# A change to a kernel

A Trainium2 kernel in Tile. Each change is traced through the code before it is run; then its result is given, and at the end why.

## The inputs

From the reference program:

~~~python
D_MODEL = 1024
BATCH = 1
SEQ = 512
DEPTH = 1
POOL_WIDTH = D_MODEL // 2
POOL_GROUPS = 4
POOL_GROUP_WIDTH = POOL_WIDTH // POOL_GROUPS
POOL_WINDOWS = (2, 4, 8, 16)
CONV_WIDTH = D_MODEL // 2
CONV_KERNEL = 31
N_BRANCHES = 2
IN_WIDTH = POOL_WIDTH + 2 * CONV_WIDTH + N_BRANCHES * D_MODEL
PEER_HEADS = 8
PEER_KEY_DIM = 256
PEER_HALF_DIM = PEER_KEY_DIM // 2
N_KEYS = 128
N_EXPERTS = N_KEYS * N_KEYS
PEER_TOPK_HALF = 16
PEER_TOPK = 16
PEER_CHUNK = 128
N_MOD = 6
EPS = 1e-6
HEAD_DIM = 64
N_DIFF_HEADS = (D_MODEL // 2) // (2 * HEAD_DIM)
N_DIL_HEADS = (D_MODEL // 2) // HEAD_DIM
DIFF_WIDTH = N_DIFF_HEADS * 2 * HEAD_DIM
DIL_WIDTH = N_DIL_HEADS * HEAD_DIM
MIX_WIDTH = DIFF_WIDTH + DIL_WIDTH
D_FF = 256 * ((8 * D_MODEL // 3 + 255) // 256)
DILATED_CONFIGS = ((128, 1), (512, 4), (2048, 16))
NUM_BUCKETS = 32
MAX_DISTANCE = 2048
N_BIAS_COLS = 2 * N_DIFF_HEADS + N_DIL_HEADS
Q_BLOCK = 128
_drawn_inputs = setup_inputs
def setup_inputs(seed=0):
    out = dict(first_inputs(seed))
    for name, value in second_inputs(seed + 1).items():
        if name != "x":
            out[name + "_2"] = value
    return out
def setup_inputs(seed=0):
    import zlib
    import numpy as np
    out = dict(_drawn_inputs(seed))
    spreads = {}
    factors = {'ada_b': 4.127,
     'norm1_g': 4.018,
     'b_in': 8.0,
     'pool_scale': 5.26,
     'dw_bias': 21.537,
     'conv_ln_g': 13.855,
     'conv_ln_b': 60.373,
     'norm2_g': 10.03,
     'lambda_q1_2': 2.762,
     'lambda_k2_2': 7.878,
     'ffn2_norm_2': 3.183}
    for name, (base, spread) in spreads.items():
        noise = np.random.default_rng([zlib.crc32(name.encode()), seed]).standard_normal(out[name].shape)
        drawn = base * np.exp(spread * noise) if base else spread * noise
        out[name] = __import__('jax').numpy.asarray(drawn.astype(out[name].dtype))
    for name, factor in factors.items():
        out[name] = (out[name] * factor).astype(out[name].dtype)
    return out
~~~

## The kernel

This version passes the check below. Parts that the changes do not touch are left out, as marked.

~~~python
import math
import numpy as np
import concourse.bass as bass
from concourse import mybir
F32 = mybir.dt.float32
F32R = mybir.dt.float32r
BF16 = mybir.dt.bfloat16
I32 = mybir.dt.int32
U32 = mybir.dt.uint32
AF = mybir.ActivationFunctionType
ALU = mybir.AluOpType
AX = mybir.AxisListType
PSUM = bass.MemoryType.PSUM
DRAM = bass.MemoryType.DRAM
S = 512
D = 1024
P = 128
DC = D // P
FF = 2816
FC = FF // P
EPS = 1e-6
TD = 384
NH = 8
NE = 128
TB = 8
OB = 3
NTAP = 7
WINDOWS = (8, 15, 16, 17)
TG = 32
GI = 4
IB = 16
BPICK, BDRAIN = 1, 2
BRIDGE = 2
MASK = -1.0e30
CROWS, _o = [], 0
for _a, _k in ((0, 1), (1, 1), (2, 1), (3, 1), (4, 1), (5, 3), (8, 8)):
    CROWS.append((_a, _k, 16 // (_a + 1), _o))
    _o += _k * (16 // (_a + 1))
NCAND = _o
STARTS = [o + i * w for _, k, w, o in CROWS for i in range(k)]
VCOLS = {}
_n = 0
for _name, _w in (("norm1_g", 8), ("norm2_g", 8), ("final_g", 8), ("ffn1_norm_2", 8), ("mix_norm_2", 8),
                  ("ffn2_norm_2", 8), ("final_norm_2", 8), ("b_in", 28), ("pool_scale", 4), ("dw_bias", 4),
                  ("conv_ln_g", 4), ("conv_ln_b", 4), ("ada_b", 48), ("subln_gain_2", 1), ("dw_kernel", 124)):
    VCOLS[_name] = (_n, _w)
    _n += _w
VW = _n
def body(nc, tc, A, out, stop=None):
    from contextlib import ExitStack
    top = ExitStack()
    pool = lambda stack, name, bufs=1, **kw: stack.enter_context(
        tc.tile_pool(name=name, bufs=bufs, reuse_waits="tile", **kw))
    sqb = 2
    const = pool(top, "const")
    tmps = []
    def tmp_in(stack):
        tmps.append(pool(stack, "tmp", 2))
    class _Tmp:
        def tile(self, *a, **k):
            return tmps[-1].tile(*a, **k)
    tmp = _Tmp()
    xpool = pool(top, "xres")
    dram = pool(top, "scr", space=DRAM)
    ident = const.tile([P, P], F32, name="ident")
    ones = const.tile([P, P], F32, name="ones")
    vec = const.tile([P, VW], F32, name="vec")
    iotaf = const.tile([P, P], F32, name="iotaf")
    iotab = const.tile([P, 16], BF16, name="iotab")
    startf = const.tile([P, 32], F32, name="startf")
    starts = const.tile([P, 32], BF16, name="starts")
    eps2 = const.tile([P, 2], F32, name="eps2")
    epst = eps2[:, 0:1]
    nc.vector.memset(ones, 1.0)
    nc.vector.memset(epst, EPS)
    def col(name, c):
        o, w = VCOLS[name]
        return vec[:, o + c:o + c + 1]
    def split(hi, lo, src, lo_eng=None):
        nc.scalar.copy(hi, src)
        (lo_eng or nc.vector).tensor_sub(lo, src, hi.bitcast(F32))
    def mm3(ps, whi, wlo, ahi, alo, first, last):
        nc.tensor.matmul(ps, whi, ahi, start=first, stop=False)
        nc.tensor.matmul(ps, whi, alo, start=False, stop=False)
        nc.tensor.matmul(ps, wlo, ahi, start=False, stop=last)
    class Lin:
        def __init__(self, stack, wbufs=4, sbufs=3, psum=None, lo_engs=(None,)):
            self.lo_engs = list(lo_engs)
            self.w = pool(stack, "wraw", wbufs)
            self.s = pool(stack, "wsp", sbufs)
            self.p = psum
        def bank(self):
            return self.p.tile([P, S], F32, tag="mm", name="mm")
        def raw(self, src, kc):
            raw = self.w.tile([P, 4, 256], F32, tag="raw", name="raw")
            nc.sync.dma_start(raw[:, :kc], src)
            return raw
        def weights(self, src, kc):
            return self.split(self.raw(src, kc), kc)
        def split(self, raw, kc):
            hi = self.s.tile([P, 4, 256], F32R, tag="whi", name="whi")
            lo = self.s.tile([P, 4, 256], F32R, tag="wlo", name="wlo")
            eng = self.lo_engs[0]
            self.lo_engs = self.lo_engs[1:] + [eng]
            split(hi[:, :kc], lo[:, :kc], raw[:, :kc], eng)
            return hi, lo
        def product(self, w_ap, KC, acts, mg, k_first=0):
            ps = [self.bank() for _ in range(2)]
            for k0 in range(k_first, k_first + KC, 4):
                kc = min(4, k_first + KC - k0)
                hi, lo = self.weights(w_ap[mg, :, k0 * 256:(k0 + kc) * 256].rearrange("p (k n) -> p k n", n=256), kc)
                for k in range(kc):
                    ah, al = acts(k0 + k)
                    for j in range(2):
                        mm3(ps[j], hi[:, k, j * P:(j + 1) * P], lo[:, k, j * P:(j + 1) * P], ah, al,
                            k0 + k == k_first, k0 + k == k_first + KC - 1)
            return ps
        def __call__(self, w_ap, KC, acts, mgs, evac, k_first=0):
            for mg in mgs:
                for j, ps in enumerate(self.product(w_ap, KC, acts, mg, k_first)):
                    evac(mg * 2 + j, ps)
    def fsum(ps, chunks):
        for n, c in enumerate(chunks):
            nc.tensor.matmul(ps, ones, c, start=n == 0, stop=n == len(chunks) - 1)
        return ps
    class Sum2:
        def __init__(self, n, direct=2, eng=None):
            self.n, self.direct, self.got, self.acc, self.parts = n, direct, 0, None, []
            self.eng = eng or nc.gpsimd
        def add(self, x, scale=1.0):
            k = self.got
            self.got += 1
            t = tmp.tile([P, S], F32, tag="sq", name="sq", bufs=sqb)
            nc.scalar.activation(t, x, AF.Square, scale=scale)
            if k >= self.n - self.direct:
                self.parts.append(t)
            elif self.acc is None:
                self.acc = t
            else:
                self.eng.tensor_add(self.acc, self.acc, t)
        def total(self, bank):
            return fsum(bank, ([self.acc] if self.acc is not None else []) + self.parts)
        def rstd(self, bank, width, r=None):
            ps = self.total(bank)
            sd = tmp.tile([P, S], F32, tag="sd", name="sd", bufs=1)
            nc.scalar.activation(sd, ps, AF.Sqrt, bias=epst, scale=1.0 / width)
            if r is None:
                r = tmp.tile([P, S], F32, tag="rstd", name="rstd", bufs=1)
            nc.vector.reciprocal(r, sd)
            return r
    def shift_split(hi, lo, v, shift):
        nc.scalar.activation(hi, v, AF.Identity, bias=shift)
        nc.vector.scalar_tensor_tensor(lo, v, shift, hi.bitcast(F32), op0=ALU.add, op1=ALU.subtract)
    def pair(pl, name, c, bufs=1):
        return (pl.tile([P, S], F32R, tag=f"{name}h{c}", name=f"{name}h{c}", bufs=bufs),
                pl.tile([P, S], F32R, tag=f"{name}l{c}", name=f"{name}l{c}", bufs=bufs))
    def gains(pl, g):
        o = []
        for c in range(DC):
            hl = pair(pl, "g", c)
            nc.scalar.mul(hl[0], X[c], g(c))
            nc.vector.scalar_tensor_tensor(hl[1], X[c], g(c), hl[0].bitcast(F32), op0=ALU.mult, op1=ALU.subtract)
            o.append(hl)
        return o
    st1 = ExitStack()
    tmp_in(st1)
    adap = pool(st1, "ada", 2)
    X = [xpool.tile([P, S], F32, name=f"x{c}") for c in range(DC)]
    cb = adap.tile([P, D], F32, name="cb", bufs=1)
    adaw = {}
    mod = const.tile([P, 48], F32, name="mod")
    gs1 = const.tile([P, 8], F32, name="gs1")
    gs2 = const.tile([P, 8], F32, name="gs2")
    o_ab, o_n1, o_n2 = (VCOLS[n][0] for n in ("ada_b", "norm1_g", "norm2_g"))
    def ada_load(j, t=None):
        adaw[j] = b2.tile([P, D], F32, tag="adat", name="adat", bufs=2) if t is None else t
        nc.sync.dma_start(adaw[j], A["ada_w"][j])
    def ada(j):
        if j not in adaw:
            ada_load(j)
        t = adaw.pop(j)
        nc.vector.tensor_tensor_reduce(out=t, in0=t, in1=cb, scale=1.0, scalar=0.0, op0=ALU.mult, op1=ALU.add,
                                       accum_out=mod[:, j:j + 1])
    pmm = pool(st1, "pmm", 8, space=PSUM)
    lin = Lin(st1, psum=pmm)
# ... lines 186 to 188 left out
    PAD = 30
    sgl = [b1.tile([P, S], F32, tag=f"yc{c}", name=f"sgl{c}") for c in range(4)]
    glu = [b1.tile([P, PAD + S], F32, tag=f"glu{c}", name=f"glu{c}") for c in range(4)]
    pch = [b1.tile([P, 16 + S], F32, tag=f"pch{c}", name=f"pch{c}") for c in range(4)]
    sg2 = [b1.tile([P, 2 * S], F32, name=f"sg{c}") for c in range(8)]
# ... lines 194 to 197 left out
    def ev_in(m, ps):
        if 8 <= m < 12:
            nc.scalar.activation(sgl[m - 8], ps, AF.Sigmoid, bias=col("b_in", m))
        elif 4 <= m < 8:
            nc.vector.scalar_tensor_tensor(glu[m - 4][:, PAD:], ps, col("b_in", m), sgl[m - 4], op0=ALU.add,
                                           op1=ALU.mult)
        elif m < 4:
            nc.scalar.activation(pch[m][:, 16:], ps, AF.Identity, bias=col("b_in", m))
        else:
            nc.scalar.activation(sg[m - 12], ps, AF.Sigmoid, bias=col("b_in", m))
    raws, whl = {}, {}
    def load(k):
        for n, j in enumerate((8 + k, k)):
            if j not in adaw:
                ada_load(j, sg2[2 * (k % 3) + n])
        raws[k] = lin.raw(A["w_in"][2:6, :, k * 256:(k + 1) * 256].rearrange("m p n -> p m n"), 4)
    def weights(k):
        whl[k] = lin.split(raws.pop(k), 4)
    def shift_gain(k):
        ada(k)
        nc.vector.tensor_add(mod[:, k:k + 9:8], mod[:, k:k + 9:8], vec[:, o_ab + k:o_ab + k + 9:8])
        nc.vector.scalar_tensor_tensor(gs1[:, k:k + 1], mod[:, 8 + k:9 + k], 1.0, vec[:, o_n1 + k:o_n1 + k + 1],
                                       op0=ALU.add, op1=ALU.mult)
# ... lines 221 to 224 left out
    for c in range(DC):
        (nc.scalar if c % 2 else nc.sync).dma_start(X[c], A["xT"][:, c * S:(c + 1) * S])
    nc.gpsimd.iota(iotaf, pattern=[[1, P]], base=0, channel_multiplier=0,
                   allow_small_or_imprecise_dtypes=True)
    nc.gpsimd.iota(iotab, pattern=[[1, 16]], base=0, channel_multiplier=0, allow_small_or_imprecise_dtypes=True)
    ada_load(8, sg2[0])
    load(0)
    load(1)
    invc = b1.tile([P, 4, 16], F32, name="invc")
    nc.scalar.activation(cb[0:1], cb[0:1], AF.Silu)
    cps = [lin.bank() for _ in range(2)]
    for n in range(2):
        nc.tensor.matmul(cps[n], ones[0:1], cb[0:1, n * S:(n + 1) * S], start=True, stop=True)
    nc.scalar.copy(cb[:, :S], cps[0])
    nc.vector.tensor_copy(cb[:, S:], cps[1])
    sq = sgl + sg[12:]
    ps = lin.bank()
    for c in range(DC):
        nc.scalar.activation(sq[c], X[c], AF.Square)
        if c in (4, 5, 6):
            nc.vector.tensor_add(sq[3], sq[3], sq[c])
    for n, c in enumerate((0, 1, 2, 3, 7)):
        nc.tensor.matmul(ps, ones, sq[c], start=n == 0, stop=n == 4)
    ada(8)
    nc.scalar.activation(eps2[:, 1:2], cb[:, 0:1], AF.Sqrt, bias=epst, scale=0.0)
    sd = tmp.tile([P, S], F32, tag="sd", name="sd", bufs=1)
    nc.scalar.activation(sd, ps, AF.Sqrt, bias=epst, scale=1.0 / D)
    nc.scalar.dma_start(startf, bass.AP(tensor=A["starts"].tensor, offset=A["starts"].offset, ap=[[0, P], [1, 32]]))
    nc.scalar.dma_start(invc.rearrange("p g t -> p (g t)"),
                      bass.AP(tensor=A["invc"].tensor, offset=A["invc"].offset, ap=[[0, P], [1, 64]]))
    r1 = tmp.tile([P, S], F32, tag="rstd", name="rstd", bufs=1)
    nc.vector.reciprocal(r1, sd)
    shift_gain(0)
    first = [lin.bank() for _ in range(8)]
    H = []
    for k in range(DC):
        if k + 2 < DC:
            load(k + 2)
        h = tmp.tile([P, S], F32, tag="ht", name="ht", bufs=2)
# ... lines 264 to 275 left out
        for w, x in ((hi, hl[0]), (hi, hl[1]), (lo, hl[0])):
            for m in range(8):
                j = m % 2 * P
                nc.tensor.matmul(first[m], w[:, m // 2, j:j + P], x, start=k == 0 and w is hi and x is hl[0],
                                 stop=k == DC - 1 and w is lo)
    o_dw = VCOLS["dw_kernel"][0]
    dw = lambda c, j: vec[:, o_dw + c * 31 + j:o_dw + c * 31 + j + 1]
    ycv = [None] * 4
    def tap(c, j):
        if j == 0:
            ycv[c] = b1.tile([P, S], F32, tag=f"yc{c}", name=f"ycv{c}")
            nc.vector.tensor_scalar(ycv[c], glu[c][:, 0:S], dw(c, 0), col("dw_bias", c), op0=ALU.mult, op1=ALU.add)
        else:
            nc.vector.scalar_tensor_tensor(ycv[c], glu[c][:, j:j + S], dw(c, j), ycv[c], op0=ALU.mult, op1=ALU.add)
    taps = [(c, j) for j in range(31) for c in range(4)]
    rest = list(range(16, 48))
    order1 = [0, 1] + list(range(6, 14))
    PM = [None] * 4
    def window(c):
        cur = pch[c]
        for i in range(c + 1):
            nxt = b1.tile([P, 16 + S], F32, tag="pwin", name="pwin", bufs=2)
# ... lines 298 to 302 left out
        m_ = tmp.tile([P, S], F32, tag="ht", name="ht", bufs=2)
# ... lines 304 to 308 left out
        split(PM[c][0], PM[c][1], m_)
    steps = [(mg, k0) for mg in order1 for k0 in (0, 4)]
    raws, whl = {}, {}
    def w_load(i):
        if i < len(steps):
            mg, k0 = steps[i]
            raws[i] = lin.raw(A["w_in"][mg, :, k0 * 256:(k0 + 4) * 256].rearrange("p (k n) -> p k n", n=256), 4)
    def w_split(i):
        if i < len(steps):
            whl[i] = lin.split(raws.pop(i), 4)
    for i in range(4):
# ... lines 320 to 323 left out
    for c in range(4):
        ev_in(8 + c, first[4 + c])
        ev_in(4 + c, first[c])
    nc.sync.dma_start(ident, A["ident"])
    for i, (mg, k0) in enumerate(steps):
        w_load(i + 4)
        w_split(i + 2)
# ... lines 331 to 335 left out
        if k0 == 0:
            ps = [lin.bank() for _ in range(2)]
        hi, lo = whl.pop(i)
        for k in range(4):
# ... lines 340 to 342 left out
        if k0:
            for j in range(2):
                ev_in(mg * 2 + j, ps[j])
    for t in taps:
        tap(*t)
# ... lines 348 to 351 left out
    pw = b1.tile([P, 4, P], F32, name="pw")
    nc.sync.dma_start(pw.rearrange("p g n -> p (g n)"), A["pool_w"])
    pwh = b1.tile([P, 4, P], F32R, name="pwh")
    pwl = b1.tile([P, 4, P], F32R, name="pwl")
    split(pwh, pwl, pw)
    PG = []
    for c in range(4):
        ps = lin.bank()
        mm3(ps, pwh[:, c], pwl[:, c], PM[c][0], PM[c][1], True, True)
        hl = pair(b1, "pm", c)
        nc.scalar.mul(hl[0], ps, col("pool_scale", c))
        nc.vector.scalar_tensor_tensor(hl[1], ps, col("pool_scale", c), hl[0].bitcast(F32), op0=ALU.mult,
                                       op1=ALU.subtract)
        PG.append(hl)
    YP = sg[:DC]
    def ada_next(n):
        for _ in range(n):
            ada(rest.pop(0))
    def pool_up(mgs):
        lin(A["pool_up"], 4, lambda k: PG[k], mgs, lambda m, ps: nc.vector.tensor_mul(YP[m], ps, sg[m]))
    ps = fsum(lin.bank(), ycv)
    ql = Sum2(4, direct=4)
    for c in range(4):
        nc.vector.scalar_tensor_tensor(ycv[c], ps, -1.0 / 512, ycv[c], op0=ALU.mult, op1=ALU.add)
        ql.add(ycv[c])
    pool_up(range(2))
    rl = ql.rstd(lin.bank(), 512)
    CV = []
    for c in range(4):
        nc.vector.tensor_mul(ycv[c], ycv[c], rl)
        t = tmp.tile([P, S], F32, tag="ht", name="ht", bufs=2)
        nc.scalar.activation(t, ycv[c], AF.Silu, scale=col("conv_ln_g", c), bias=col("conv_ln_b", c))
        hl = (b1.tile([P, S], F32R, tag=f"glu{c}", name=f"cvh{c}"),
              b1.tile([P, S], F32R, tag=f"pch{c}", name=f"cvl{c}"))
        split(hl[0], hl[1], t)
        CV.append(hl)
    pool_up(range(2, 4))
    ada_next(8)
    MG = [pair(b2, "mg", c) for c in range(DC)]
    def ev_conv(m, ps):
        t = tmp.tile([P, S], F32, tag="ht", name="ht", bufs=2)
        nc.vector.tensor_mul(t, ps, sg[8 + m])
        nc.vector.tensor_add(YP[m], YP[m], t)
        split(MG[m][0], MG[m][1], YP[m])
    for mg in range(4):
        lin(A["conv_out"], 4, lambda k: CV[k], (mg,), ev_conv)
        ada_next(2)
    nc.vector.tensor_add(mod[:, 16:24], mod[:, 16:24], vec[:, o_ab + 16:o_ab + 24])
    q2 = Sum2(DC)
    def ev_out(m, ps):
        nc.vector.scalar_tensor_tensor(X[m], ps, mod[:, 16 + m:17 + m], X[m], op0=ALU.mult, op1=ALU.add)
        q2.add(X[m])
    for mg in range(4):
        lin(A["w_out"], DC, lambda k: MG[k], (mg,), ev_out)
        ada_next(4)
        if mg == 2:
            nc.vector.tensor_add(mod[:, 24:40], mod[:, 24:40], vec[:, o_ab + 24:o_ab + 40])
            nc.vector.scalar_tensor_tensor(gs2, mod[:, 32:40], 1.0, vec[:, o_n2:o_n2 + 8], op0=ALU.add, op1=ALU.mult)
    r2 = q2.rstd(lin.bank(), D, const.tile([P, S], F32, tag="r2", name="r2"))
    b2s.close()
    tmps.pop()
    st1.close()
    def dump(ts):
        for c in range(DC):
            nc.sync.dma_start(out[c * P:(c + 1) * P, :], ts[c])
        top.close()
    if stop == "x1":
        return dump(X)
    NT = S // P
    GT = TD // P
    NK = NH * 16
    HALF = NE // 2
    ep = ExitStack()
    h2p = pool(ep, "h2")
    up = ExitStack()
    upool = pool(up, "u", 2)
    pact = pool(up, "pact", 2, space=PSUM)
    R = lambda stack, name, bufs=1, **kw: pool(stack, name, bufs, side="right", **kw)
# ... lines 430 to 434 left out
    lin = Lin(wq, psum=pool(wq, "pmm", 4, space=PSUM), lo_engs=(nc.gpsimd,))
    qp = pool(wq, "qp", 3)
    keys = qp.tile([P, 2 * P], F32, name="keys", bufs=1)
    nc.sync.dma_start(keys, A["keys"])
    H2 = []
    h2t = h2p.tile([P, D], F32, name="h2t")
    for c in range(DC):
        h = tmp.tile([P, S], F32, tag="ht", name="ht", bufs=2)
        nc.vector.scalar_tensor_tensor(h, X[c], gs2[:, c:c + 1], r2, op0=ALU.mult, op1=ALU.mult)
        hl = pair(h2p, "h2", c)
        shift_split(hl[0], hl[1], h, mod[:, 24 + c:25 + c])
        H2.append(hl)
        nc.vector.tensor_scalar(h[:, TD:], h[:, TD:], mod[:, 24 + c:25 + c], None, op0=ALU.add)
        pt = psc.tile([P, P], F32, tag="aux", name="pt")
        nc.tensor.transpose(pt, h[:, TD:], ident)
        nc.scalar.copy(h2t[:, c * P:(c + 1) * P], pt)
    VV = vvp.tile([P, 2, NT, NH, 16], F32, name="VV")
    II = vvp.tile([P, 2, NT, NH, 16], U32, name="II")
    torder = [GT] + list(range(GT))
    LOWEST = -3.0e38
    def top16(pl, n, lists):
        reps = [pl.tile([P, n], F32, tag=f"rep{n}", name="rep", bufs=4) for _ in lists]
        for x, v, i in lists:
            nc.vector.max(out=v[:, :8], in_=x)
        for x, v, i in lists:
            nc.vector.max_index(out=i[:, :8], in_max=v[:, :8], in_values=x)
        for (x, v, i), r in zip(lists, reps):
            nc.vector.match_replace(out=r, in_to_replace=v[:, :8], in_values=x, imm_value=LOWEST)
        for (x, v, i), r in zip(lists, reps):
            nc.vector.max(out=v[:, 8:], in_=r)
        for (x, v, i), r in zip(lists, reps):
            nc.vector.max_index(out=i[:, 8:], in_max=v[:, 8:], in_values=r)
    def ev_q(m, ps):
        h, half = divmod(m, 2)
        q = qp.tile([P, S], F32, tag="q", name="q")
        nc.scalar.copy(q, ps)
        sp = psc.tile([P, NT, P], F32, tag="aux", name="sp")
        for t in range(NT):
            nc.tensor.matmul(sp[:, t, :], q[:, t * P:(t + 1) * P], keys[:, half * P:(half + 1) * P], start=True,
                             stop=True)
        sc = qp.tile([P, NT, P], F32, tag="scs", name="scs")
        nc.scalar.copy(sc, sp)
        top16(qp, P, [(sc[:, t, :], VV[:, half, t, h, :], II[:, half, t, h, :]) for t in torder])
    lin(A["w_query"], DC, lambda k: H2[k], range(8), ev_q)
    tmps.pop()
    wq.close()
    I1 = h2p.tile([P, NT, NK], F32, name="I1")
    I2 = h2p.tile([P, NT, NK], F32, name="I2")
    GA = h2p.tile([P, NT, NK], F32, name="GA")
    idx = h2p.tile([P, NK], I32, name="idx")
    act = h2p.tile([P, NK], F32, name="act")
# ... lines 486 to 488 left out
    def reduce16(dst, x):
        for w in (8, 4, 2):
            nc.vector.tensor_add(x[:, :, :, :w], x[:, :, :, :w], x[:, :, :, w:2 * w])
        nc.vector.tensor_add(dst, x[:, :, :, 0], x[:, :, :, 1])
    def choose(t):
        IF = tp.tile([P, 2, NH, 16], BF16, tag="IF", name="IF")
        nc.vector.tensor_copy(IF, II[:, :, t])
        cand = tp.tile([P, NH, NCAND], F32, tag="cand", name="cand")
        for a, n, w, o in CROWS:
            v1 = VV[:, 0, t, :, a:a + n]
            v2 = VV[:, 1, t, :, :w]
            nc.vector.tensor_add(cand[:, :, o:o + n * w].rearrange("p h (a b) -> p h a b", a=n),
                                 v1[:, :, :, None].to_broadcast([P, NH, n, w]),
                                 v2[:, :, None, :].to_broadcast([P, NH, n, w]))
        ts = tp.tile([P, NH, 16], F32, tag="ts", name="ts", bufs=2)
        pos = tp.tile([P, NH, 16], U32, tag="pos", name="pos", bufs=2)
# ... lines 505 to 508 left out
        ex = tp.tile([P, NH, 16], F32, tag="ex", name="ex")
        nc.vector.tensor_sub(ex, ts, ts[:, :, 0:1].to_broadcast([P, NH, 16]))
        pf = tp.tile([P, NH, 16], BF16, tag="pf", name="pf")
        nc.vector.tensor_copy(pf, pos)
        yield
        ge = tp.tile(B16, BF16, tag="ge", name="ge")
        x = tp.tile(B16, BF16, tag="x", name="x", bufs=2)
        nc.vector.tensor_tensor(ge, pf[:, :, :, None].to_broadcast(B16), starts[:, None, None, :16].to_broadcast(B16),
                                op=ALU.is_ge)
        nc.vector.tensor_sub(x[:, :, :, :15], ge[:, :, :, :15], ge[:, :, :, 1:])
        nc.vector.tensor_copy(x[:, :, :, 15:], ge[:, :, :, 15:])
        nc.vector.tensor_mul(x, x, IF[:, 0][:, :, None, :].to_broadcast(B16))
        yield
        reduce16(I1[:, t].rearrange("p (h k) -> p h k", h=NH), x)
        x = tp.tile(B16, BF16, tag="x", name="x", bufs=2)
        sa = tp.tile([P, NH, 16], BF16, tag="sa", name="sa")
        nc.vector.tensor_mul(x, ge, starts[:, None, None, 16:].to_broadcast(B16))
        yield
        reduce16(sa, x)
        nc.vector.tensor_sub(sa, pf, sa)
        x = tp.tile(B16, BF16, tag="x", name="x", bufs=2)
        nc.vector.tensor_tensor(x, sa[:, :, :, None].to_broadcast(B16), iotab[:, None, None, :].to_broadcast(B16),
                                op=ALU.is_equal)
        yield
        nc.vector.tensor_mul(x, x, IF[:, 1][:, :, None, :].to_broadcast(B16))
        reduce16(I2[:, t].rearrange("p (h k) -> p h k", h=NH), x)
        yield
        nc.scalar.activation(ex, ex, AF.Exp)
        if t == GT:
            e = tp.tile([P, NK], F32, tag="ef", name="ef")
            nc.vector.scalar_tensor_tensor(e, I1[:, t], float(P), I2[:, t], op0=ALU.mult, op1=ALU.add)
            nc.vector.tensor_copy(idx, e)
        sm = tp.tile([P, NH], F32, tag="sm", name="sm")
        nc.vector.tensor_reduce(sm, ex, axis=AX.X, op=ALU.add)
        nc.vector.reciprocal(sm, sm)
        nc.vector.tensor_mul(GA[:, t].rearrange("p (h k) -> p h k", h=NH), ex,
                             sm[:, :, None].to_broadcast([P, NH, 16]))
    Asc = {}
    Gsc = [dram.tile([TD // TG, P, IB * TG], F32, name=f"gsc{b}") for b in range(NE // IB)]
    gb = {}
    U = {}
    def u_load(i):
        raw = upool.tile([P, DC, P], F32, tag="uraw", name="uraw", bufs=3)
        nc.sync.dma_start(raw.rearrange("p c e -> p (c e)"), A["uT"][i])
        U[i] = [raw]
    def u_prep(i):
        hi = upool.tile([P, DC, P], F32R, tag="uhi", name="uhi", bufs=3)
        lo = upool.tile([P, DC, P], F32R, tag="ulo", name="ulo", bufs=3)
        split(hi, lo, U[i][0])
        U[i] = [hi, lo]
    def u_main(i):
        hi, lo = U[i]
        ps = pact.tile([P, TD], F32, tag="act", name="act")
        for c in range(DC):
            mm3(ps, hi[:, c], lo[:, c], H2[c][0][:, :TD], H2[c][1][:, :TD], c == 0, c == DC - 1)
        U[i] = ps
    def u_post(i, spill=False):
        g = upool.tile([P, TD], F32, tag="ga", name="ga", bufs=3)
        nc.scalar.activation(g, U[i], AF.Gelu_apprx_tanh)
        U[i] = g
        if spill:
            Asc[i] = dram.tile([P, TD], F32, name=f"asc{i}")
            nc.scalar.dma_start(Asc[i], g)
    rows = []
    todo = [("u", k) for k in range(NK)] + [("v", k) for k in range(NK)]
    LAG = 3
    def use(table, k, r):
        if table == "u":
            nc.vector.tensor_tensor_reduce(out=r, in0=r, in1=h2t, scale=1.0, scalar=0.0, op0=ALU.mult, op1=ALU.add,
                                           accum_out=act[:, k:k + 1])
            if k == NK - 1:
                nc.scalar.activation(act, act, AF.Gelu_apprx_tanh)
                nc.vector.tensor_mul(act, act, GA[:, GT])
        elif k == 0:
            nc.vector.tensor_scalar(gb["acc"], r, act[:, 0:1], None, op0=ALU.mult)
        else:
            nc.vector.scalar_tensor_tensor(gb["acc"], r, act[:, k:k + 1], gb["acc"], op0=ALU.mult, op1=ALU.add)
    def pick(n=1):
        for _ in range(n):
            if len(rows) >= LAG or (rows and not todo):
                use(*rows.pop(0))
            if todo:
                table, k = todo.pop(0)
                r = upool.tile([P, D], F32, tag="row", name="row", bufs=4)
                nc.gpsimd.indirect_dma_start(out=r, out_offset=None, in_=A[table],
                                             in_offset=bass.IndirectOffsetOnAxis(ap=idx[:, k:k + 1], axis=0))
                rows.append((table, k, r))
    pieces = []
    def gate_t(t):
        pt = pg.tile([P, 3, P], F32, tag="pt", name="pt3", bufs=1)
        for j, src in enumerate((I1, I2, GA)):
            nc.tensor.transpose(pt[:, j], src[:, t], ident)
        gb["t3"] = gp.tile([P, 3, P], F32, tag="t3", name="t3", bufs=2)
        nc.scalar.copy(gb["t3"], pt)
    def gate_rows(t, q):
# ... lines 604 to 606 left out
        ob = gp.tile([P, TB, P], F32, tag="ob", name="ob", bufs=OB)
        oa = gp.tile([P, TB, P], F32, tag="oa", name="oa", bufs=OB)
# ... lines 609 to 615 left out
    def gate_times(t, q, ob, oa, t3):
        for j in range(TB):
            k = q * TB + j
            nc.scalar.activation(oa[:, j], oa[:, j], AF.Copy, scale=t3[:, 2, k:k + 1])
        return t, q, ob, oa
    def gate_mm(t, q, ob, oa):
        g, o = divmod(t * P + q * TB, TG)
        if o == 0:
            gb["st"] = gp.tile([P, P, TG], F32, tag="st", name="st", bufs=2)
        for h in range(TB // 4):
            ps = pg.tile([P, P, 4], F32, tag="pg", name="pg", bufs=5)
            for j in range(4):
                nc.tensor.matmul(ps[:, :, j], ob[:, 4 * h + j], oa[:, 4 * h + j], start=True, stop=True)
            nc.scalar.copy(gb["st"][:, :, o + 4 * h:o + 4 * h + 4], ps)
        if o + TB == TG:
            for b in range(NE // IB):
                pieces.append((Gsc[b][g], gb["st"][:, b * IB:(b + 1) * IB].rearrange("p i t -> p (i t)")))
    def piece(n):
        for _ in range(min(n, len(pieces))):
            nc.sync.dma_start(*pieces.pop(0))
# ... lines 636 to 643 left out
    def slot(dve=None, after=None, picks=0, drain=1):
# ... lines 645 to 670 left out
        def dve():
            nonlocal nu, steps
            while steps < csteps:
                next(gens[steps // 7], None)
                steps += 1
            while nu < min(want, len(units), max(0, steps // 7 - 1) * (P // TB)):
                made.append(gate_rows(*units[nu]))
                nu += 1
            ready.extend(gate_times(*e) for e in eqs)
        def after():
            for o in old:
                gate_mm(*o)
# ... lines 683 to 685 left out
        slot(picks=BPICK, drain=BDRAIN)
# ... lines 687 to 692 left out
    gb["acc"] = gacc = vp.tile([P, D], F32, name="gacc", bufs=1)
    ps = [pv.tile([P, S], F32, name=f"pv{c}") for c in range(2 * GT)]
    V, VG = {}, {}
    nv = 0
    def v_load(i):
        raw = vp.tile([P, D], F32, tag="vraw", name="vraw", bufs=4)
# ... lines 699 to 701 left out
        if (kind, i // GI) not in VG:
            for k in [k for k in VG if k[0] == kind]:
                del VG[k]
            vg = VG[kind, i // GI] = vp.tile([P, TD // TG, GI, TG], F32, tag=f"vg{kind}", name="vg", bufs=2)
# ... lines 706 to 709 left out
        if i in Asc:
            a = vp.tile([P, TD], F32, tag="va", name="va", bufs=4)
            nc.sync.dma_start(a, Asc[i])
        V[i] = raw, g, a
    def v_prep(i):
        raw, g, a = V[i]
        if a is None:
            a = U.pop(i)
        hi = vp.tile([P, D], F32R, tag="vhi", name="vhi")
        lo = vp.tile([P, D], F32R, tag="vlo", name="vlo")
        nc.scalar.copy(hi, raw)
        at = a.rearrange("p (g t) -> p g t", t=TG)
        nc.vector.tensor_mul(at, at, g)
        ch = vp.tile([P, TD], F32R, tag="ch", name="ch")
        cl = vp.tile([P, TD], F32R, tag="cl", name="cl")
# ... lines 725 to 728 left out
    def v_main(i):
        nonlocal nv
        hi, lo, ch, cl = V.pop(i)
        for t in range(GT):
            for s2 in range(2):
                mm3(ps[2 * t + s2], ch[:, t * P:(t + 1) * P], cl[:, t * P:(t + 1) * P],
                    hi[:, s2 * S:(s2 + 1) * S], lo[:, s2 * S:(s2 + 1) * S], nv == 0, nv == NE - 1)
        nv += 1
    while (ui + BRIDGE) % GI:
        slot(picks=BPICK)
# ... lines 739 to 753 left out
    AHEAD = 4
    def do_load(j):
        if j < len(jobs) and jobs[j] not in loaded:
            loaded.add(jobs[j])
            load[jobs[j][0]](jobs[j][1])
    slot(picks=BPICK)
    for j in range(AHEAD):
        do_load(j)
    for _ in range(BRIDGE - 1):
        slot(picks=BPICK)
    todo0 = len(todo) + len(rows)
    for j, (kind, i) in enumerate(jobs):
        do_load(j + AHEAD)
        if j == 0 and jobs[0] not in prepped:
            prep[kind](i)
        if j + 1 < len(jobs) and jobs[j + 1] not in prepped:
            prep[jobs[j + 1][0]](jobs[j + 1][1])
        main[kind](i)
        if kind == "U":
            u_post(i)
        left = todo0 - todo0 * (j + 1) // (len(jobs) - 4)
        pick(max(0, len(todo) + len(rows) - max(left, 0)))
    while rows:
        pick(1)
    order.__exit__(None, None, None)
    nc.vector.tensor_add(mod[:, 40:48], mod[:, 40:48], vec[:, o_ab + 40:o_ab + 48])
    acc = [vp.tile([P, D], F32, name=f"acc{t}", bufs=1) for t in range(GT)] + [gacc]
    for t in range(GT):
        nc.scalar.copy(acc[t][:, :S], ps[2 * t])
        nc.vector.tensor_copy(acc[t][:, S:], ps[2 * t + 1])
    for c in range(DC):
        pt = pv.tile([P, S], F32, tag=f"pv{c % 4}", name="ptr")
        for t in range(NT):
            nc.tensor.transpose(pt[:, t * P:(t + 1) * P], acc[t][:, c * P:(c + 1) * P], ident)
        nc.vector.scalar_tensor_tensor(X[c], pt, mod[:, 40 + c:41 + c], X[c], op0=ALU.mult, op1=ALU.add)
    vs.close()
    up.close()
    ep.close()
    if stop == "x2":
        return dump(X)
    sqb = 3
    st2 = ExitStack()
    tmp_in(st2)
    pmm = pool(st2, "pmm", 4, space=PSUM)
    pat = pool(st2, "pat", 1, space=PSUM)
    lin = Lin(st2, wbufs=3, psum=pmm)
    mp = pool(st2, "mix")
    gpool = pool(st2, "gains")
    def finish():
        st2.close()
        return dump(X)
    gg = mp.tile([P, DC], F32, name="gg")
    o_f, o_g1 = VCOLS["final_g"][0], VCOLS["ffn1_norm_2"][0]
    nc.vector.tensor_mul(gg, vec[:, o_f:o_f + DC], vec[:, o_g1:o_g1 + DC])
    hs = gains(gpool, lambda c: gg[:, c:c + 1])
    def sbank():
        return pat.tile([P, S], F32, tag="s", name="sum", bufs=2)
    r3 = mp.tile([P, S], F32, name="r3")
    squares = {}
    def square_two(fp):
        for name in "lh":
            for c in range(DC):
                q = fp.tile([P, S], F32, tag=f"hd{name}{FC - 1 - c}", name="sq")
                nc.scalar.activation(q, X[c], AF.Square, scale=col("final_g", c) if name == "l" else 1.0)
                if c:
                    nc.vector.tensor_add(squares[name], squares[name], q)
                else:
                    squares[name] = q
    def rstd_two():
        p3 = fsum(sbank(), [squares["h"]])
        sq = tmp.tile([P, S], F32, tag="sd", name="sd", bufs=1)
        nc.vector.tensor_scalar(sq, p3, EPS, EPS * EPS * D, op0=ALU.mult, op1=ALU.add)
        nc.vector.tensor_add(sq, sq, fsum(sbank(), [squares["l"]]))
        nc.scalar.activation(sq, sq, AF.Sqrt, scale=1.0 / D)
        r = tmp.tile([P, S], F32, tag="rstd", name="rstd", bufs=1)
        nc.vector.reciprocal(r, sq)
        squares["p"] = p3
        return r
    def scale_x():
        sd3 = tmp.tile([P, S], F32, tag="ht", name="sd3", bufs=2)
        nc.scalar.activation(sd3, squares["p"], AF.Sqrt, bias=epst, scale=1.0 / D)
        nc.vector.reciprocal(r3, sd3)
        for c in range(DC):
            nc.vector.scalar_tensor_tensor(X[c], X[c], col("final_g", c), r3, op0=ALU.mult, op1=ALU.mult)
    Rd = dram.tile([16, 640], F32, name="rd")
    lam = mp.tile([P, 4], F32, name="lam")
    sub = mp.tile([P, 1], F32, name="sub")
    def mixer_inputs():
        bs = ExitStack()
        bp = R(bs, "bias")
        rb = bp.tile([32, 16], F32, name="rb")
        oh = bp.tile([32, 640], F32, name="oh")
        bc = bp.tile([16, 640], F32, name="bc")
# ... lines 847 to 849 left out
        for o, n in ((0, 512), (512, 128)):
            ps = lin.bank()
            nc.tensor.matmul(ps[:16, :n], rb, oh[:, o:o + n], start=True, stop=True)
            nc.vector.tensor_add(bc[:, o:o + n], bc[:, o:o + n], ps[:16, :n])
        nc.sync.dma_start(Rd, bc)
        lt = bp.tile([P, 4, 64], F32, name="lt")
        nc.sync.dma_start(lt.rearrange("p a b -> p (a b)"),
                          bass.AP(tensor=A["lams"].tensor, offset=A["lams"].offset, ap=[[0, P], [1, 256]]))
        for j in range(2):
            nc.vector.tensor_tensor_reduce(out=lt[:, 2 * j], in0=lt[:, 2 * j], in1=lt[:, 2 * j + 1], scale=1.0, scalar=0.0,
                                           op0=ALU.mult, op1=ALU.add, accum_out=lam[:, j:j + 1])
        nc.scalar.activation(lam[:, 0:2], lam[:, 0:2], AF.Exp)
# ... lines 862 to 866 left out
    def ffn(i, hs, rstd, before=None, then=None):
        fs = ExitStack()
        fp = R(fs, "ffn")
        hid = [None] * FC
        sl = {}
        if before:
            before(fp)
        def ev_g(m, ps):
            sl[m] = fp.tile([P, S], F32, tag="sl", name="sl", bufs=3)
            nc.vector.tensor_mul(sl[m], ps, r)
            nc.scalar.activation(sl[m], sl[m], AF.Silu)
        def ev_u(m, ps):
            t = tmp.tile([P, S], F32, tag="ht", name="ht", bufs=2)
            nc.vector.tensor_mul(t, ps, r)
            nc.vector.tensor_mul(t, t, sl.pop(m))
            hid[m] = pair(fp, "hd", m)
            split(hid[m][0], hid[m][1], t)
        r = None
        for j in range(FF // 256):
            pg_ = lin.product(A[f"ffn{i}_w_gate_2"], DC, lambda k: hs[k], j)
            r = r or rstd()
            pu_ = lin.product(A[f"ffn{i}_w_up_2"], DC, lambda k: hs[k], j)
            for n in range(2):
                ev_g(2 * j + n, pg_[n])
            for n in range(2):
                ev_u(2 * j + n, pu_[n])
            if j == 0 and then:
                then()
            if j == 4 and then:
                mixer_inputs()
        q = Sum2(DC, direct=0 if i == 1 else 2)
        def ev_d(m, ps):
            nc.vector.scalar_tensor_tensor(X[m], ps, 0.5, X[m], op0=ALU.mult, op1=ALU.add)
            q.add(X[m])
        lin(A[f"ffn{i}_w_down_2"], FC, lambda k: hid[k], range(4), ev_d)
        fs.close()
        return q
    q = ffn(1, hs, rstd_two, square_two, scale_x)
    if stop == "f1":
        return finish()
    ms = ExitStack()
    ap_ = R(ms, "attn", 3)
    M = gains(gpool, lambda c: col("mix_norm_2", c))
    QK = {}
    def ev_qk(m, ps):
        QK[m] = ap_.tile([P, S], F32, name=f"qk{m}", bufs=1)
        if m // 4 in (0, 3):
            tiles = lambda x: x.rearrange("p (t q) -> p t q", q=P)
            nc.vector.scalar_tensor_tensor(tiles(QK[m])[:, :, ::-1], tiles(ps), 0.125, tiles(r), op0=ALU.mult, op1=ALU.mult)
        else:
            nc.vector.tensor_mul(QK[m], ps, r)
    VT = [ap_.tile([P, D], F32, name=f"vt{t}", bufs=1) for t in range(NT)]
    def lin_qk(mg):
        lin(A["w_in_2"], DC, lambda k: M[k], (mg,), ev_qk)
    def lin_v(mg, o):
        ps = [lin.bank() for _ in range(NT)]
        for k0 in range(0, DC, 4):
            hi, lo = lin.weights(A["w_in_2"][mg, :, k0 * 256:(k0 + 4) * 256].rearrange("p (k n) -> p k n", n=256), 4)
            for k in range(4):
                ah, al = M[k0 + k]
                for t in range(NT):
                    sl_ = slice(t * P, (t + 1) * P)
                    mm3(ps[t][:, :256], ah[:, sl_], al[:, sl_], hi[:, k], lo[:, k], k0 + k == 0, k0 + k == DC - 1)
        for t in range(NT):
            nc.scalar.mul(VT[t][:, o:o + 256], ps[t][:, :256], rT[:, t:t + 1])
    O = [None] * DC
    def scores(qt, kt, r0, m, i):
        n = (i + 1) * P
        ps = pat.tile([P, S], F32, tag="s", name="s", bufs=2)
        nc.tensor.matmul(ps[:, :n], qt[r0:r0 + 64, i * P:(i + 1) * P], kt[r0:r0 + 64, :n], start=True, stop=True)
        s_ = ap_.tile([P, S], F32, tag="s", name="s_", bufs=4)
        st_ = ap_.tile([P, 4], F32, tag="st", name="st_", bufs=8)
        nc.vector.tensor_tensor_reduce(out=s_[:, :n], in0=ps[:, :n], in1=strips[m][:, 384 - i * P:384 - i * P + n],
                                       scale=1.0, scalar=-3.0e38, op0=ALU.add, op1=ALU.max, accum_out=st_[:, 0:1])
        nc.vector.tensor_scalar(st_[:, 1:2], st_[:, 0:1], -1.0, None, op0=ALU.mult)
        nc.scalar.activation(s_[:, :n], s_[:, :n], AF.Exp, bias=st_[:, 1:2], accum_out=st_[:, 2:3])
        nc.vector.reciprocal(st_[:, 3:4], st_[:, 2:3])
        return s_, st_[:, 3:4]
    def strip(m):
        strips[m] = ap_.tile([P, S], F32, tag="strip", name="strip", bufs=3)
        nc.sync.dma_start(strips[m], bass.AP(tensor=Rd.tensor, offset=Rd.offset + m * 640, ap=[[1, P], [1, S]]))
    strips = {}
    def probs_t(a, i, at):
        n = i + 1
        ps = pat.tile([P, S], F32, tag="t", name="pT")
        for k in range(n):
            nc.tensor.transpose(ps[:, k * P:(k + 1) * P], a[:, k * P:(k + 1) * P], ident)
        nc.scalar.copy(at[:, :n, i * P:(i + 1) * P], ps[:, :n * P].rearrange("p (k q) -> p k q", k=n))
    def pv_mm(ps, rows, at, c0, w):
        for k in range(NT):
            nc.tensor.matmul(ps[rows, k * P:].rearrange("p (t q) -> p t q", q=P), VT[k][:, c0:c0 + w],
                             at[:, k, k * P:].rearrange("p (t q) -> p t q", q=P)[:, :, ::-1], start=k == 0,
                             stop=k == NT - 1, skip_group_check=True)
    def diff_head(h):
        strip(2 * h)
        strip(2 * h + 1)
        at = ap_.tile([P, NT, S], F32, tag="at", name="at", bufs=2)
# ... lines 964 to 970 left out
        ps = pat.tile([P, S], F32, tag="o", name="o")
        pv_mm(ps, slice(0, P), at, h * P, P)
        o = ap_.tile([P, S], F32, tag="o", name="o", bufs=2)
        nc.scalar.copy(o, ps)
        qo = Sum2(1, direct=1)
        qo.add(o)
        ro = qo.rstd(pat.tile([P, S], F32, tag="o", name="fs"), P)
# ... lines 978 to 980 left out
    def dil_pair(j):
        ps = pat.tile([P, S], F32, tag="o", name="o")
        for s2 in range(2):
            h = 2 * j + s2
            strip(8 + h)
            at = ap_.tile([P, NT, S], F32, tag="at", name="at", bufs=2)
# ... lines 987 to 992 left out
        O[4 + j] = pair(gpool, "g", j)
        nc.scalar.copy(O[4 + j][0], ps)
        nc.vector.tensor_sub(O[4 + j][1], ps, O[4 + j][0].bitcast(F32))
    pss = [lin.product(A["w_in_2"], DC, lambda k: M[k], 0)]
    r = q.rstd(sbank(), D)
    pss.append(lin.product(A["w_in_2"], DC, lambda k: M[k], 1))
    rT = ap_.tile([P, NT], F32, name="rT", bufs=1)
    for m in range(4):
        ev_qk(m, pss[m // 2][m % 2])
    for mg in range(2, 4):
        lin_qk(mg)
    ps = sbank()
    for t in range(NT):
        nc.tensor.transpose(ps[:, t * P:(t + 1) * P], r[:, t * P:(t + 1) * P], ident)
    nc.vector.tensor_copy(rT, ps[:, ::P])
    lin_v(4, 0)
# ... lines 1009 to 1014 left out
    q = Sum2(DC, direct=0)
    def ev_o(m, ps):
        nc.vector.tensor_add(X[m], X[m], ps)
    def ev_o2(m, ps):
        nc.vector.tensor_add(X[m], X[m], ps)
        q.add(X[m])
    for j in range(4):
        dil_pair(j)
        lin(A["w_out_2"], 4, lambda k: O[k], (j,), ev_o)
    lin(A["w_out_2"], 4, lambda k: O[k], range(4), ev_o2, k_first=4)
    ms.close()
    if stop == "mix":
        return finish()
    hs = gains(gpool, lambda c: col("ffn2_norm_2", c))
    qm = q
    q = ffn(2, hs, lambda: qm.rstd(sbank(), D))
    if stop == "f2":
        return finish()
    r = q.rstd(lin.bank(), D)
    for c in range(DC):
        nc.vector.scalar_tensor_tensor(X[c], X[c], col("final_norm_2", c), r, op0=ALU.mult, op1=ALU.mult)
    finish()
def layout(inputs):
    g = {k: np.asarray(v) for k, v in inputs.items()}
    cc = np.ascontiguousarray
    def w256(w):
        K, M = w.shape
        return cc(w.reshape(K // P, P, M // 256, 256).transpose(2, 1, 0, 3)).reshape(M // 256, P, K // P * 256)
    def cols(v):
        return v.reshape(-1, P).T
    a = {}
    a["xT"] = cc(g["x"][0].T.reshape(DC, P, S).transpose(1, 0, 2)).reshape(P, DC * S)
    a["c"] = cc(g["c"])
    a["ada_w"] = cc(g["ada_w"][0].T).reshape(48, P, D)
    vs = []
    for name in VCOLS:
        if name == "dw_kernel":
            k = g[name][0]
            vs.append(cc(k.T.reshape(4, P, 31).transpose(1, 0, 2)).reshape(P, 124))
        else:
            vs.append(cols(g[name].reshape(-1)))
    a["vec"] = cc(np.concatenate(vs, axis=1))
# ... lines 1057 to 1065 left out
    a["lams"] = cc(np.concatenate([g[n].reshape(1, 64) for n in ("lambda_q1_2", "lambda_k1_2", "lambda_q2_2",
                                                                "lambda_k2_2")], axis=1))
    a["ident"] = np.eye(P, dtype=np.float32)
    a["starts"] = np.array([STARTS + [b - c for b, c in zip(STARTS, [0] + STARTS[:-1])]], np.float32)
    t = np.arange(16)
# ... lines 1071 to 1078 left out
    a["mult"] = np.concatenate([np.tile(md, (8, 1)), np.tile(ml, (8, 1))]).astype(np.float32)
    a["invc"] = np.stack([1.0 / np.minimum(t + 1, w) for w in (2, 4, 8, 16)]).astype(np.float32).reshape(1, 64)
    return a
_INS = ['x', 'c', 'ada_w', 'ada_b', 'norm1_g', 'w_in', 'b_in', 'pool_w', 'pool_scale', 'pool_up', 'dw_kernel', 'dw_bias',
        'conv_ln_g', 'conv_ln_b', 'conv_out', 'w_out', 'norm2_g', 'w_query', 'sub_keys_1', 'sub_keys_2', 'expert_u',
# ... lines 1084 to 1086 left out
def kernel(**inputs):
# ... lines 1088 to 1092 left out
    for name, a in layout({n: inputs[n] for n in _INS}).items():
        arrays[f"in_{name}_dram"] = a
        args[name] = nc.dram_tensor(f"in_{name}_dram", a.shape, mybir.dt.from_np(a.dtype), kind="ExternalInput").ap()
    out = nc.dram_tensor("out_0_dram", (D, S), F32, kind="ExternalOutput").ap()
# ... lines 1097 to 1099 left out
    got = r.results[0]["out_0_dram"]
    return np.ascontiguousarray(np.asarray(got).T).reshape(1, S, D)
~~~

## The check

Each version is built for the chip and then run in the instruction-level simulator with its race detector on. The run must end, and the outputs must be finite and agree with the reference within bounds. A version can fail by a data race, a semaphore race, a deadlock, NaN or inf, wrong values, a read of memory that it has not written, or a refusal by the build. The simulator fills memory that was never written with NaN and refuses most reads of bytes that still belong to an earlier tile. Tile gives a tile its slot at its first write; tiles of one tag take their slots in the order in which the code first writes them, while other ready work may be reordered; a deadlock over slots is found when the kernel is built.

## Change 1, to the kernel above

~~~diff
--- before.py
+++ after.py
@@ -51,7 +51,7 @@
     top = ExitStack()
     pool = lambda stack, name, bufs=1, **kw: stack.enter_context(
         tc.tile_pool(name=name, bufs=bufs, reuse_waits="tile", **kw))
-    sqb = 2
+    sqb = 3
     const = pool(top, "const")
     tmps = []
     def tmp_in(stack):
@@ -139,7 +139,9 @@
             else:
                 self.eng.tensor_add(self.acc, self.acc, t)
         def total(self, bank):
-            return fsum(bank, ([self.acc] if self.acc is not None else []) + self.parts)
+            return fsum(bank, self.chunks())
+        def chunks(self):
+            return ([self.acc] if self.acc is not None else []) + self.parts
         def rstd(self, bank, width, r=None):
             ps = self.total(bank)
             sd = tmp.tile([P, S], F32, tag="sd", name="sd", bufs=1)
@@ -148,6 +150,26 @@
                 r = tmp.tile([P, S], F32, tag="rstd", name="rstd", bufs=1)
             nc.vector.reciprocal(r, sd)
             return r
+    def rstd_wide(bank, chunks, width, r):
+        ps = bank()
+        nt = S // P
+        for t in range(nt):
+            for n, c in enumerate(chunks):
+                nc.tensor.matmul(ps[:, t:t + 1], c[:, t * P:(t + 1) * P], ones[:, 0:1], start=n == 0,
+                                 stop=n == len(chunks) - 1)
+        r4 = tmp.tile([P, 2 * nt], F32, tag="r4", name="r4", bufs=1)
+        nc.scalar.activation(r4[:, :nt], ps[:, :nt], AF.Sqrt, bias=epst, scale=1.0 / width)
+        nc.vector.reciprocal(r4[:, nt:], r4[:, :nt])
+        wide = bank()
+        for t in range(nt):
+            nc.tensor.matmul(wide[:, t * P:(t + 1) * P], r4[:, nt + t:nt + t + 1].to_broadcast([P, P]), ident,
+                             start=True, stop=True)
+        if r is None:
+            return wide
+        nc.scalar.copy(r, wide)
+        return r
+    def load_sqrt():
+        nc.scalar.activation(eps2[:, 1:2], epst, AF.Sqrt, bias=epst, scale=0.0)
     def shift_split(hi, lo, v, shift):
         nc.scalar.activation(hi, v, AF.Identity, bias=shift)
         nc.vector.scalar_tensor_tensor(lo, v, shift, hi.bitcast(F32), op0=ALU.add, op1=ALU.subtract)
@@ -402,12 +424,14 @@
         nc.vector.scalar_tensor_tensor(X[m], ps, mod[:, 16 + m:17 + m], X[m], op0=ALU.mult, op1=ALU.add)
         q2.add(X[m])
     for mg in range(4):
+        if mg == 3:
+            load_sqrt()
         lin(A["w_out"], DC, lambda k: MG[k], (mg,), ev_out)
         ada_next(4)
         if mg == 2:
             nc.vector.tensor_add(mod[:, 24:40], mod[:, 24:40], vec[:, o_ab + 24:o_ab + 40])
             nc.vector.scalar_tensor_tensor(gs2, mod[:, 32:40], 1.0, vec[:, o_n2:o_n2 + 8], op0=ALU.add, op1=ALU.mult)
-    r2 = q2.rstd(lin.bank(), D, const.tile([P, S], F32, tag="r2", name="r2"))
+    r2 = rstd_wide(lin.bank, q2.chunks(), D, const.tile([P, S], F32, tag="r2", name="r2"))
     b2s.close()
     tmps.pop()
     st1.close()
@@ -898,7 +922,10 @@
         def ev_d(m, ps):
             nc.vector.scalar_tensor_tensor(X[m], ps, 0.5, X[m], op0=ALU.mult, op1=ALU.add)
             q.add(X[m])
-        lin(A[f"ffn{i}_w_down_2"], FC, lambda k: hid[k], range(4), ev_d)
+        lin(A[f"ffn{i}_w_down_2"], FC, lambda k: hid[k], range(3), ev_d)
+        if i == 2:
+            load_sqrt()
+        lin(A[f"ffn{i}_w_down_2"], FC, lambda k: hid[k], (3,), ev_d)
         fs.close()
         return q
     q = ffn(1, hs, rstd_two, square_two, scale_x)
@@ -1030,7 +1057,7 @@
     q = ffn(2, hs, lambda: qm.rstd(sbank(), D))
     if stop == "f2":
         return finish()
-    r = q.rstd(lin.bank(), D)
+    r = rstd_wide(lin.bank, q.chunks(), D, None)
     for c in range(DC):
         nc.vector.scalar_tensor_tensor(X[c], X[c], col("final_norm_2", c), r, op0=ALU.mult, op1=ALU.mult)
     finish()
~~~

### Trace

1. Hunks in order.
   - `sqb = 2` becomes 3: tag "sq" in the stage-1 `tmp` pool gains one [128,512] F32 slot, 2048 B per partition.
   - `Sum2.total` is split and `chunks()` returns the same list.
   - `rstd_wide` is new: two "mm" banks, tile "r4" [P,8] F32, N=1 matmuls, and a broadcast stationary operand against `ident`. `load_sqrt` is new: it writes `eps2[:, 1:2]`.
   - The `w_out` loop calls `load_sqrt()` at mg == 3, and `r2` comes from `rstd_wide`.
   - `ffn` splits its down projection into `range(3)` and `(3,)`, with `load_sqrt()` between them when i == 2.
   - The last norm takes `r` as a PSUM tile.

2. Space in stage 1, formed from the printed tiles.
   - const: 512+512+1120+512+32+128+64+32+192+32+32+2048 = 5216. X: 16384. cb: 4096.
   - tmp: sq 6144, sd 2048, rstd 2048, ht 4096, r4 32 = 14368.
   - Lin: 16384 + 24576 = 40960.
   - b1: yc 8192, glu 8704, pch 8448, sg2 32768, pwin 4224, invc 256, pw/pwh/pwl 6144, pm 16384 = 85120.
   - b2: adat 8192, mg 32768 = 40960.
   - The sum is 207104 B. The Trainium skill's SBUF page gives about 208 KiB usable, which leaves about 5,700 B. Lines that create `PM` and `H` tiles are left out and may share the pm and mg tags; the printed lines show no overflow. Stage 2 already had `sqb = 3` and gains only 32 B.

3. Does the "sq" ring deadlock in `rstd_wide` for `q2 = Sum2(DC)`? n = 8, direct = 2. Add 0 makes `acc` = t0. Adds 1 to 5 each take a slot, are added into acc by gpsimd, and are released. Adds 6 and 7 stay in `parts`. Live at the end are t0, t6 and t7, which is three tiles.
   - The old `fsum` reads acc once, so acc could be released before t7 was written, and two slots sufficed.
   - The new loop reads acc again for t = 1, 2, 3, after the t = 0 matmul on t7. With two slots, t7 would want acc's slot while acc still waits on matmuls queued behind t7.
   - With `sqb = 3`, t7 takes the slot left by t5 once its `tensor_add` has run. That line needs no matmul, so there is no cycle.

4. Does the third slot upset `ql = Sum2(4, direct=4)`? It has four parts and keeps `rstd`, so each tile is read by one matmul. t3 needs t0 released, and the t0 matmul needs only t0. This is the former situation with one more slot. `Sum2(1, direct=1)` and the `direct=0` sums use the old path in stage 2, where `sqb` was already 3.

5. Do the column groups in one bank spoil each other? Trip t = 0: `ps[:, 0:1]`, acc with start=True, t6, then t7 with stop. Trip t = 1: column 1, start again. Trip t = 3: column 3. The Trainium skill's PSUM page says `first_mm` clears has_written bits over the bank, not data. Each column's group is finished before the next start, and matmuls write in program order, so columns 0 to 2 keep their sums. No two groups are open together.

6. Are the values right? The matmul gives `lhsT.T @ rhs`, so `ps[p, t]` = sum over k of `c[k, t*128+p]`, the sum over features for token t*128+p. `r4[:, :4]` = sqrt(ps/1024 + EPS), and `r4[:, 4:]` is its reciprocal. Only `ps[:, :4]` is read and all four columns are written, so no unwritten PSUM is read.
   - In the second product, lhsT[k, m] = r4[k, 4+t] for every m and rhs is `ident`, so out[m, n] = r4[n, 4+t]. Token t*128+n gets its own rstd on every partition, which is the layout the old `r` had. The other terms are finite values times zero.

7. Operand legality.
   - lhsT is [128,128] F32 in SBUF; rhs `ones[:, 0:1]` is F32 with N = 1; the output column is 4-byte aligned in one bank.
   - The broadcast lhsT has 128 partitions with a free step of 0, an ordinary element step within each partition. The partition dimension still steps one row. Both matmul operands are F32, so no dtypes are mixed.
   - The wide output has 512 columns = 2048 B, exactly one bank.

8. Who writes `ident`, `ones` and `epst` first? `ones` and `epst` come from memsets at the top of `body`. `ident` is loaded by `nc.sync.dma_start(ident, A["ident"])` before the `steps` loop, well ahead of `r2`. Tile orders both by its access history.

9. `load_sqrt` reads `epst` (column 0) and writes column 1. With scale 0 the result is sqrt(EPS), finite. No printed line reads column 1, and an earlier activation writes it on the same engine. Scheduling it early or late changes no value. A table load is placed before activations that need one, so the other functions are unaffected.

10. Banks and closures. In stage 1 `lin.bank` is taken twice from eight "mm" slots, and `scalar.copy(r, wide)` runs before the pools close. `tmps.pop()` follows, so "r4" comes from the live stage-1 pool. In the last norm `tmps[-1]` is the stage-2 pool and "mm" has four slots. The down projection's banks are each released by their `ev_d`, so two banks are available.

11. The last norm with `r` in PSUM: `scalar_tensor_tensor(X[c], X[c], col(...), r)` has in0 and the scalar in SBUF and in1 in PSUM. The PSUM page allows VectorE one PSUM tensor input, and this is one. Its eight reads (c = 0, 3, 7) follow the last broadcast matmul through Tile's dependencies, and `wide` is not reused before `finish()`.

12. The split down projection: `range(3)` yields m = 0 to 5 and `(3,)` yields m = 6, 7. `ev_d` and `q` are the same objects, so `q.got` goes on from 6 to 8 and in ffn 2 the last two still enter `parts`. `hid` is complete. In ffn 2 direct = 2, so three "sq" tiles are live against three slots, as in step 3. In ffn 1 the behaviour is as before.

13. Weighing: no fault was found. The riskiest new access is the repeated read of acc across the four columns while t6 and t7 are held, and `sqb = 3` closes it. Next is the broadcast stationary operand, legal by step 7 and right by step 6. What remains uncertain is the unseen stage-1 space and any builder check on a step-0 weight. The forecast is a pass.

Verdict before the run: it passes the check (chance of passing: 88 in 100).

### Result

The version passed the check. It also gave the right result on a Trainium2 chip.

## Why change 1 passed

A near version deadlocked:

~~~text
DeadlockException: Deadlock detected!
Tile sq_1415 (needed by I-1416, InstActivation from kernel.py::134) is waiting for a slot of tag 'sq' (without tag= or offset=, a tile's tag is its name) of pool 'tmp' (bufs=2); all of that tag's slots are held by sq_1409, sq_1412.
Tile whi_1703 (needed by I-1705, InstTensorCopy from kernel.py::80) is waiting for a slot of tag 'whi' (without tag= or offset=, a tile's tag is its name) of pool 'wsp' (bufs=3); all of that tag's slots are held by whi_1547, whi_1581, whi_1655.
[cut]
~~~

From that version to this one:

~~~diff
--- before.py
+++ after.py
@@ -52,5 +52,5 @@
     pool = lambda stack, name, bufs=1, **kw: stack.enter_context(
         tc.tile_pool(name=name, bufs=bufs, reuse_waits="tile", **kw))
-    sqb = 2
+    sqb = 3
     const = pool(top, "const")
     tmps = []
@@ -398,5 +398,5 @@
         ql.add(ycv[c])
     pool_up(range(2))
-    rl = rstd_wide(lin.bank, ql.chunks(), 512, tmp.tile([P, S], F32, tag="rstd", name="rstd", bufs=1))
+    rl = ql.rstd(lin.bank(), 512)
     CV = []
     for c in range(4):
~~~

The easiest place to break is the life of the "sq" tiles. `rstd_wide` loops over `t` outside `chunks`, so every chunk is read again on later trips, and the first chunk cannot be released until after the last one has been read. All chunks must therefore hold slots together. For `q2` and the ffn 2 sum (n = 8, direct = 2) that is acc plus two parts, three tiles, and `sqb = 3` fits them. `ql = Sum2(4, direct=4)` has four parts; it fits because `rl = ql.rstd(lin.bank(), 512)` reads each part in one matmul of `fsum`.

The near version passed `ql.chunks()` to `rstd_wide` with `sqb = 2`. Its message has `sq_1415`, needed by an activation (the Square in `add`), waiting for a slot while `sq_1409` and `sq_1412` hold both. The even spacing of three fits consecutive `ql` adds (likely; the message does not name `ql`). The `whi_1703` wait is likely a knock-on. The deciding rule, that a slot is freed only after a tile's last reader, follows from the message and the loop order. Each of the two differing lines closes one case: the `ql` line its four tiles, `sqb = 3` the three of `q2`. By count, three slots with the old `ql` line would still fall one short, and two slots with the new line would fail at `q2`; both not run.

The trace in hindsight. Steps 3 and 4 decided it: three live tiles for `q2` against three slots, and `ql` left on the single-read path. Step 12 carries the count to ffn 2. Recounted, step 2 gives 207104 B with small tiles rounded up to 32 B, leaving about 5,700 B of about 208 KiB. That sum rested on left-out lines for the `PM` and `H` tiles; the build's acceptance settles that the kernel fits, not the exact total. The result, on the simulator and on the chip, also settles the doubt about the step-0 broadcast stationary operand, as used here, and the last norm's single PSUM input. Step 4 did not count what `ql` would need on the wide path, four slots, which is the case the near version met.

To carry over. When a reduction over several tiles of one tag is changed so that each tile is read in every trip of an outer loop, count all the tiles held at once for each caller and compare with the tag's `bufs`, since a single-read sum can manage with fewer slots.
